# A change to a kernel

A Trainium2 kernel in raw Bass for eight cores. Each change is traced through the code before it is run; then its result is given, and at the end why.

## The inputs

From the reference program:

~~~python
D_MODEL = 1024
BATCH = 8
SEQ = 4096
DEPTH = 1
N_HEADS = 8
HEAD_DIM = 64
D_ATTN = N_HEADS * HEAD_DIM
BLOCK = 256
TOPK = 3
Q_CHUNK = 32
NUM_BUCKETS = 32
MAX_DISTANCE = 128
D_RNN = D_MODEL
RNN_BLOCKS = 16
RNN_BLOCK_DIM = D_RNN // RNN_BLOCKS
CONV_WIDTH = 4
LRU_C = 8.0
D_FF = 4 * D_MODEL
EPS = 1e-6
IN_SPLITS = (D_ATTN, D_ATTN, D_ATTN, D_RNN, D_RNN, D_MODEL, D_MODEL)
D_IN = sum(IN_SPLITS)
kernel_name = "hybrid_moba_rglru_gated_block"
def setup_inputs(seed: int = 0) -> dict:
    key = jax.random.key(seed)
    ks = jax.random.split(key, 20)
    L, D = DEPTH, D_MODEL
    nrm = lambda k, shape, s: jax.random.normal(k, shape, jnp.float32) * s
    u = jax.random.uniform(ks[13], (L, D_RNN), jnp.float32, minval=0.9, maxval=0.999)
    sa = u ** (1.0 / LRU_C)
    lam = jnp.log(sa) - jnp.log1p(-sa)
    return {
        "x": nrm(ks[0], (BATCH, SEQ, D), 1.0),
        "norm1_w": 1.0 + nrm(ks[1], (L, D), 0.02),
        "w_in": nrm(ks[2], (L, D, D_IN), D ** -0.5),
        "b_gate": nrm(ks[3], (L, 2, D), 0.1),
        "q_norm_w": 1.0 + nrm(ks[4], (L, HEAD_DIM), 0.02),
        "k_norm_w": 1.0 + nrm(ks[5], (L, HEAD_DIM), 0.02),
        "rel_bias": nrm(ks[6], (NUM_BUCKETS, N_HEADS), 0.2),
        "conv_w": nrm(ks[7], (L, CONV_WIDTH, D_RNN), CONV_WIDTH ** -0.5),
        "conv_b": nrm(ks[8], (L, D_RNN), 0.02),
        "w_rg_a": nrm(ks[9], (L, RNN_BLOCKS, RNN_BLOCK_DIM, RNN_BLOCK_DIM), RNN_BLOCK_DIM ** -0.5),
        "b_rg_a": nrm(ks[10], (L, D_RNN), 0.1),
        "w_rg_i": nrm(ks[11], (L, RNN_BLOCKS, RNN_BLOCK_DIM, RNN_BLOCK_DIM), RNN_BLOCK_DIM ** -0.5),
        "b_rg_i": nrm(ks[12], (L, D_RNN), 0.1),
        "lru_lambda": lam,
        "w_proj_attn": nrm(ks[14], (L, D_ATTN, D), D_ATTN ** -0.5),
        "w_proj_rnn": nrm(ks[15], (L, D_RNN, D), D_RNN ** -0.5),
        "w_out": nrm(ks[16], (L, D, D), D ** -0.5),
        "norm2_w": 1.0 + nrm(ks[17], (L, D), 0.02),
        "w_ff1": nrm(ks[18], (L, D, D_FF), D ** -0.5),
        "w_ff2": nrm(ks[19], (L, D_FF, D), D_FF ** -0.5),
    }
~~~

## The kernel

This version passes the check below. Parts that the changes do not touch are left out, as marked.

~~~python
import math
import contextlib
import numpy as np
import ml_dtypes
import concourse.bass as bass
import concourse.mybir as mybir
from concourse.bass_utils import run_bass_kernel_spmd
F32 = mybir.dt.float32
BF16 = mybir.dt.bfloat16
AF = mybir.ActivationFunctionType
ALU = mybir.AluOpType
AX = mybir.AxisListType
S, D, NH, DH = 4096, 1024, 8, 64
NT, CH, NCH, TPC = 32, 512, 8, 4
# ... lines 15 to 22 left out
    large = 16 + (np.log(nf / np.float32(16)) / np.float32(math.log(8.0)) * np.float32(16)).astype(np.int32)
    large = np.minimum(large, 31)
    return np.where(n < 16, n, large)
def _host_consts():
    c = {}
    c["c_identb"] = np.eye(128, dtype=np.float32).astype(ml_dtypes.bfloat16)
    G = np.zeros((33, 384), np.float32)
    for i in range(383):
        d = i - 127
        if d < 0:
            G[32, i] = 1.0
        else:
            b = int(_t5_bucket(np.array([d]))[0])
            G[b, i] += 1.0
            G[31, i] -= 1.0
    c["c_G"] = G
    E = np.zeros((16, S), np.float32)
    for nb in range(16):
        E[nb, nb * 256:(nb + 1) * 256] = 1.0
    packs = []
    for g in range(5):
        n = 512 * (g + 1) if g < 4 else S
        packs.append(np.concatenate([E[:, :n]] * (S // n) + [np.zeros((16, S % n), np.float32)], axis=1))
    c["c_E"] = np.stack(packs).astype(ml_dtypes.bfloat16)
    c["c_Jb"] = np.eye(128, dtype=np.float32)[::-1].astype(ml_dtypes.bfloat16).copy()
    neg1 = np.zeros((16, 16), np.float32)
    ownfix = np.full((16, 16), NEG, np.float32)
    for b in range(16):
        neg1[b, b:] = -1e9
        ownfix[b, b] = 0.0
    c["c_mtab"] = np.broadcast_to(np.concatenate([neg1.reshape(-1), ownfix.reshape(-1)])[None, :], (128, 512)).copy()
    return c
# ... lines 55 to 66 stand in the diff
    since = None
    fs = []
    for u in [(u[0], int(u[1]), int(u[2])) for u in seq]:
        kind, s, i = u
        if kind == "A":
            if y:
                out.append(y)
                y = None
            out.append(u)
            since = 0
            half = (s, i)
            continue
        out.append(u)
        if since is not None:
            since += 1
            if since == 1:
                out.append(("E",) + half)
            if since == (2 if half == (NCH - 1, 1) else 3):
                out.append(("Q",) + half)
                since = None
                fs = [("F", half[0], 4 * half[1] + j) for j in range(4)]
        if fs and kind in "XG":
            out.append(fs.pop(0))
        if y and (kind == "X" or (kind, i) == ("G", 4)):
            out.append(y)
            y = None
        if kind == "X":
            y = ("Y", s, i)
    assert len(fs) == 4
    return out
def c_plan():
    dense = []
    marks = {}
    unit_len = {"R": 16, "O": 8, "W1": 8, "W2": 16, "GA": 4, "NR": 4}
    def unit(kind, *key):
        dense.append((kind, key))
    def load(what, *key):
        dense.append(("ld", (what,) + key))
    slab = [0]
    def load_slab():
        if slab[0] < NCH * 16:
            load("wsl", slab[0])
            slab[0] += 1
    for dt in range(8):
        unit("O", 0, dt)
    load_slab()
    for m in range(8):
        unit("R", NCH - 1, m)
        if m in (3, 5, 7):
            load_slab()
    load("wpa")
    for c in range(NCH):
        for half in range(2):
            w1 = [("W1", (c, half, f)) for f in range(16)]
            w2 = [("W2", (c, half, dt)) for dt in range(8)]
            nx = half == 1 and c + 1 < NCH
            for f in range(16):
                if nx:
                    if f % 2 == 0 and f < 8:
                        load("x1", c + 1, f // 2)
                dense.append(w1[f])
                if f % 4 == 3:
                    load_slab()
                if nx and f % 2 == 0:
                    if f == 0:
                        marks[c + 1] = len(dense)
                    unit("GA", c + 1, f // 2)
                    if f // 2 + 2 < 8:
                        load("tr", c + 1, f // 2 + 2)
            if nx:
# ... lines 137 to 143 stand in the diff
                if dt % 2 == 1:
                    load_slab()
                if half == 0 and dt in (3, 4) and c + 1 < NCH:
                    load("tr", c + 1, dt - 3)
                if half == 1:
                    load("st", c, dt)
                    if nx and 1 <= dt < 5:
                        load("x1", c + 1, dt + 3)
    att = []
    pend = []
    for c in range(1, NCH):
        units = [(c, h, kt) for h in range(NH) for kt in range(4 * c + 4)]
        for i, (c_, h, kt) in enumerate(units):
            step = [("S", c, h, kt)]
            pend.append((c, h, kt))
            if len(pend) > 2:
                p = pend.pop(0)
                step.append(("AV",) + p)
                if p[2] == 4 * p[0] + 3:
                    step.append(("ON",) + p[:2])
            att.append(step)
            if c > 1 and i in (4, 6, 8, 10):
# ... lines 166 to 173 stand in the diff
                    att.append([("GM", c + 1, j // 2)])
                if j == 8:
                    att.append([("MT", c + 1, 3)])
    for p in list(pend):
        step = [("AV",) + p]
        if p[2] == 4 * p[0] + 3:
            step.append(("ON",) + p[:2])
        att.append(step)
    for qt in range(4):
        att.append([("FN", NCH - 1, qt)])
    total = sum(unit_len.get(k, 0) for k, _ in dense[:marks[NCH - 1]]) - 36
    out = []
    done = 0
    j = 0
    later = []
    START = 40
    LATE = {"W1": 5, "O": 5, "GA": 4, "R": 6}
    for kind, key in dense:
        if kind == "ld":
            out.append(("ld",) + key)
            continue
        n = unit_len[kind]
        i0 = 0
        for i in range(n):
            while j < len(att) and done >= START + (total - START) * j / len(att):
                if i > i0:
                    out.append(("mm", kind, key, i0, i))
                    i0 = i
                out += att[j]
                j += 1
            while later and later[0][0] <= done:
                if i > i0:
                    out.append(("mm", kind, key, i0, i))
# ... lines 207 to 212 stand in the diff
        out.append(("end", kind, key))
        if kind in LATE:
            later.append((done + (24 if kind == "O" and key[0] == 0 else LATE[kind]), ("post", kind, key)))
            later.sort(key=lambda a: a[0])
        if kind == "O":
            w = 19 if key[0] == 0 else 0
            later.append((done + w + 9, ("sum", kind, key)))
            if key[1] == 7:
                later.append((done + w + 18, ("NR", key[0])))
                later.append((done + w + 25, ("RS", key[0])))
                later += [(done + w + 28 + 2 * d2, ("HN", key[0], d2)) for d2 in range(8)]
            later.sort(key=lambda a: a[0])
    out += [a[1] for a in later]
    assert j == len(att)
    return out
def build_nc(counts=None):
    if counts is None:
        counts = {}
        program(counts)
    return program(counts)
def program(counts):
    nc = bass.Bass("TRN2", target_bir_lowering=False)
    def dt_in(name, shape, dt=F32):
        return nc.dram_tensor(name, list(shape), dt, kind="ExternalInput").ap()
    def scr(name, shape, dt):
        return nc.dram_tensor(name, list(shape), dt, kind="Internal").ap()
    x_d = dt_in("x", [S, D]).rearrange("(n p) d -> n p d", p=128)
    xT_d = dt_in("xT", [D, S])
    wqkv_d = dt_in("wqkv_p", [3, 128, 8 * 512])
    wr_d = dt_in("wr_p", [4, 4, 128, 8 * 256])
    wpr_d = dt_in("wpr_p", [4, 128, 8 * 256])
    wpa_d = dt_in("wpa_p", [128, 4 * D])
# ... lines 245 to 250 left out
    relb_d = dt_in("rel_bias", [32, NH])
# ... lines 252 to 258 left out
    scr_w = scr("scr_w", [NH, 384], BF16)
    q_s = scr("q_s", [NCH, 2, 128, 4, 256], BF16)
    k_s = scr("k_s", [NB, 128, 4, 256], BF16)
    v_s = scr("v_s", [128, NCH, NH, VW], BF16)
# ... lines 263 to 287 left out
    BT = at("BT", 4928, [NH, 256], BF16)
    stg = ring_at("stg", 4, 9024, [4, 512], F32, 8192)
    qc0 = at("qc0", 54528, [NH, CH], BF16)
    kc0 = at("kc0", 62720, [4, CH], BF16)
    vc0 = at("vc0", 66816, [NH, VW], BF16)
    PTa = ring_at("PTa", 4, 71424, [CH], BF16, 1024)
    otma = at("otma", 75520, [4, 512], BF16)
    hk2 = at("hk2", 79616, [NH, 256], BF16)
    rcpa = at("rcpa", 83712, [4], F32)
    tabx = at("tabx", 83776, [NH], F32)
# ... lines 298 to 320 left out
    vst = [at("vst0", 208128, [NH, VW], BF16), at("vst1", 86400, [NH, VW], BF16)]
# ... lines 322 to 345 left out
    sqt = ring_at("sqt", 2, 41792, [CH], F32, 2048)
    NX1 = 12
    x1T = ring_at("x1T", 4, 45952, [CH], F32, 2048) + ring_at("x1T_", 4, 140544, [CH], F32, 2048) + ring_at("x1T__", 4, 132352, [CH], F32, 2048)
    h2T = at("h2T", 54528, [8, CH], BF16)
    rs2 = at("rs2", 62720, [CH], F32)
    rl = [at("rl0", 64768, [CH], F32), at("rl1", 80640, [CH], F32)]
    qT = [at("qT0", 83200, [NH, CH], BF16), at("qT1", 115968, [NH, CH], BF16)]
# ... lines 353 to 360 left out
    gm = at("gm", 130816, [NH, 16], F32)
    m01 = at("m01", 131328, [NH, 16], F32)
    top8 = at("top8", 131840, [NH, 8], F32)
# ... lines 364 to 370 left out
    bankf = [b[:, :] for b in banks]
# ... lines 372 to 375 left out
    SHARED = {"s_mm": "q_mm", "av_mm": "k_mm", "w2_mm": "v_mm", "op_mm": "q_tr", "fin_tr": "k_tr", "w1_mm": "h_tr", "nr_mm": "nwb_mm", "gm_mm": "s0_mm", "mk_tr": "av0_mm",
              "pa_mm": "fin0_tr", "ex": "hcp", "relu": "vcp", "ln": "kev", "rs2": "xsq", "sqx": "sqq", "on": "on0", "rcp": "rcp0", "oT": "oT0", "bias": "bias0", "op_v": "hb",
              "pa_v": "redq", "x1_v": "mulq", "h2T": "mulk", "u_v": "redk", "mT_v": "qcp", "u_p": "rstd", "mT_p": "rsq", "ss_p": "rsk", "epsk": "epsq", "xeps": "epsq",
              "gm_v": "kme", "maskb": "redk", "mskT": "BT", "m01": "wrow", "top8": "qc0z", "ss": "qkw", "conv1": "conv0", "scan": "drive", "op_p": "epsq", "op_c": "xsq",
# ... lines 380 to 393 left out
    def up(name, *key, by=1):
        n = SHARED.get(name, name)
        now[n] = now.get(n, 0) + by
        counts[(name,) + key] = now[n]
        return sem(name), by
    def ev(name, *key):
        return sem(name), last.get((name,) + key, 1)
# ... lines 401 to 408 left out
    groups = [(c, h) for c in range(1, NCH) for h in range(0, NH, PACK(c))]
    groups_of = {(c, h + j): i for i, (c, h) in enumerate(groups) for j in range(PACK(c))}
    def sync_program(e):
# ... lines 412 to 445 left out
        def store_v(c):
            e.wait_ge(*ev("vcp", 4 * c + 3))
            e.dma_start(out=v_s[:, c], in_=vc0 if c == 0 else vst[c % 2]).then_inc(*up("v_st%d" % (c % 2), c, by=16))
# ... lines 449 to 455 left out
            e.dma_start(out=hTb[c % 3], in_=h_s.rearrange("t p a b -> p t a b")[:, c * TPC:(c + 1) * TPC]).then_inc(*up("hb_in%d" % (c % 3), c, by=16))
        for t in range(4, 8):
            load_x(t)
        for t in range(0, 5):
            store_h(t)
        store_k(1)
        store_k(3)
        store_v(0)
        for t in range(TPC, NT):
            if t + 4 < NT:
                load_x(t + 4)
            if t + 1 < NT:
                store_h(t + 1)
            if t % 2 == 0 and t > TPC:
                store_q(t - 1)
                store_k(t - 1)
            if t % TPC == 0 and t > TPC:
                store_v(t // TPC - 1)
            if t == 4:
                e.dma_start(out=tabx[0:32, :], in_=relb_d).then_inc(*up("tab_in", by=16))
                e.dma_start(out=Gs[0:33, :], in_=cG_d).then_inc(*up("tab_in", by=16))
                e.dma_start(out=Js, in_=cJ_d).then_inc(*up("tab_in", by=16))
            if t == 6:
                e.dma_start(out=pvec, in_=pvec_d.rearrange("p (t j) -> p t j", t=8, j=11)).then_inc(*up("vec_in", by=16))
                e.dma_start(out=nwc, in_=nwc_d).then_inc(*up("vec_in", by=16))
                e.dma_start(out=mtab, in_=cm_d.rearrange("p (a b c) -> p a b c", a=2, b=16, c=16)).then_inc(*up("vec_in", by=16))
            if t == 7:
                e.wait_ge(*ev("wrow"))
                e.dma_start(out=scr_w, in_=wrow[0:8, :]).then_inc(*up("scr_st", by=16))
                e.wait_ge(*ev("scr_st"))
                e.dma_start(out=hk2, in_=bass.AP(scr_w.tensor, 0, [[1, 128], [384, NH], [1, 256]])).then_inc(*up("hk_in", by=16))
            if t == 16:
# ... lines 488 to 496 stand in the diff
            n = c + 1
            if gi < 2 or min(groups[gi - 2][0], 4) != min(c, 4):
                e.dma_start(out=kTr[b][64:80, :], in_=cE_d[min(c, 4)]).then_inc(*up("kv_in%d" % b, "E", gi, by=16))
            for j in range(PACK(c)):
                r0 = ((h + j) % 2) * 64
                e.dma_start(out=kTr[b][0:64, j * n * 512:(j + 1) * n * 512].rearrange("p (b n) -> p b n", n=256),
                            in_=k_s.rearrange("b p a n -> p a b n")[r0:r0 + 64, (h + j) // 2, 0:2 * n]).then_inc(*up("kv_in%d" % b, gi, by=16))
        def load_v(gi):
            c, h = groups[gi]
            b = gi % 2
            n = c + 1
            for j in range(PACK(c)):
                e.dma_start(out=Vr[b][:, j * n * VW:(j + 1) * n * VW].rearrange("p (b n) -> p b n", b=n), in_=v_s[:, 0:n, h + j]).then_inc(*up("kv_in%d" % b, gi, by=16))
        def load_kv(gi):
            if gi >= len(groups):
                return
            if gi >= 2:
                pc, ph = groups[gi - 2]
                e.wait_ge(*ev("av_mm", pc, ph + PACK(pc) - 1, 4 * pc + 3))
            load_k(gi)
            load_v(gi)
        def load_q(c):
            s = c % 2
            if c > 2:
                e.wait_ge(*ev("s_mm", c - 2, NH - 1, 4 * c - 5))
            if c > 1:
                for b in range(2):
                    e.dma_start(out=qp[:, :, b * 256:(b + 1) * 256], in_=q_s[c, b]).then_inc(*up("qp_in", c, by=16))
            for h2 in range(2):
                for b in range(2):
                    e.dma_start(out=qT[s].rearrange("p (a e) n -> p a e n", e=2)[0:64, :, h2, b * 256:(b + 1) * 256],
# ... lines 528 to 530 left out
        for kind, s, i in BU:
            if kind == "G":
# ... lines 533 to 538 left out
            if kind == "R" and s == 0:
# ... lines 540 to 548 left out
            elif kind == "R":
# ... lines 550 to 552 left out
            if kind == "X" and i == 1 and s + 1 < NCH:
                load_h(s + 1)
            if s == NCH - 1 and (kind, i) == ("X", 4):
# ... lines 556 to 566 left out
            if s == NCH - 1 and (kind, i) == ("X", 6):
                e.wait_ge(*ev("ga_mm", s, 7))
                load_v(0)
            if s == NCH - 1 and (kind, i) == ("X", 7):
# ... lines 571 to 574 left out
            if (kind, s, i) == ("R", NCH - 2, 3):
                e.dma_start(out=wo[:, 4:8, :], in_=wpo_s[:, 8:12, :]).then_inc(*up("wo_in", by=16))
        def load_x1(c, dt):
# ... lines 578 to 580 left out
            e.dma_start(out=x1T[n % NX1], in_=xT_d[dt * 128:(dt + 1) * 128, c * CH:(c + 1) * CH]).then_inc(*up("x1_%d" % (n % NX1), "in", n, by=16))
# ... lines 582 to 585 left out
        for p in PLAN:
            what = p[0]
            if what == "end" and p[1] == "O" and p[2] == (0, 7):
# ... lines 589 to 600 left out
            if what == "MT" and p[2] == 3:
                c = p[1]
                e.wait_ge(*ev("mskT", c, 3))
                for h in range(NH):
                    e.dma_start(out=qT[c % 2][64:80, h, :], in_=mskT[h * 16:(h + 1) * 16, :]).then_inc(*up("mk_in%d" % (c % 2), c, by=16))
            if what == "ld":
# ... lines 607 to 639 left out
                if kind == "x1":
                    load_x1(p[2], p[3])
                if kind == "st":
# ... lines 643 to 645 left out
                    e.dma_start(out=outT_d[dt * 128:(dt + 1) * 128, c * CH:(c + 1) * CH], in_=x1T[n % NX1]).then_inc(*up("x1_%d" % (n % NX1), "st", n, by=16))
        for n in range(NCH * 8 - NX1, NCH * 8):
            e.wait_ge(*ev("x1_%d" % (n % NX1), "st", n))
    def tensor_program(e):
# ... lines 650 to 659 left out
        def h_tr(t):
            e.wait_ge(*ev("hb", t))
            take(0)
            for dt in range(8):
                m = e.transpose(out=bankb[0][:, dt * 128:(dt + 1) * 128], in_=hb[t % 2][:, dt * 128:(dt + 1) * 128], identity=identb)
            m.then_inc(*up("h_tr", t))
            free[0] = ("hcp", t)
        na = [0]
        where = {}
# ... lines 669 to 725 left out
        def fin0(qt):
            e.wait_ge(*ev("on0", NH - 1))
# ... lines 728 to 738 left out
        def X(s, ct):
# ... lines 740 to 752 left out
        def G(s, m_):
# ... lines 754 to 775 left out
        def A(s, g):
# ... lines 777 to 782 left out
                    take(b)
                    e.matmul(out=bankf[b], lhsT=wbd[j][:, ct, :], rhs=cvb[ct % 4], start=True, stop=True).then_inc(*up(what + "_mm", s, ct))
                    where[what, s, ct] = b
                    free[b] = (what, s, ct)
        def R(s, m_):
            p, o = m_ // 2, (m_ % 2) * 128
            b = bank()
            if s == 0 and m_ % 2 == 0:
                e.wait_ge(*ev("wgr_in%d" % p))
            take(b)
            for dt in range(8):
                m = e.matmul(out=bankf[b], lhsT=wgr[p][:, dt, o:o + 128], rhs=hTb[s % 3][:, :, dt, :], start=(dt == 0), stop=(dt == 7))
            m.then_inc(*up("rg_mm", s, m_))
            where["r", s, m_] = b
            free[b] = ("r_s", s, m_)
            b = bank()
            if m_ == 0:
                e.wait_ge(*ev("orn_p", s, 7))
            take(b)
            for kt in range(8):
                m = e.matmul(out=bankf[b], lhsT=wpr[p][:, kt, o:o + 128], rhs=orn[(8 * s + kt) % 16], start=(kt == 0), stop=(kt == 7))
            m.then_inc(*up("r_mm", s, m_))
            where["o", s, m_] = b
            free[b] = ("r_v", s, m_)
        h_tr(0)
        h_tr(1)
        qkv(0, 0)
        h_tr(2)
        qkv(1, 0)
        h_tr(3)
        qkv(2, 0)
        qkv(3, 0)
# ... lines 815 to 824 stand in the diff
            for _ in range(n):
                i = ns[0]
                ns[0] += 1
                if i < 32:
                    s0(*units[i])
                if 1 <= i <= 32:
                    av0(*units[i - 1])
                if 34 <= i < 38:
                    fin0(i - 34)
        for t in range(TPC, NT):
            qkv(t, 0)
            if t > TPC:
                qk_tr(t - 1, 0)
            if t + 1 < NT:
                h_tr(t + 1)
            if t >= 10:
                att0(1)
            qkv(t, 1)
            if t > TPC:
                qk_tr(t - 1, 1)
            qkv(t, 2)
            if t >= 10:
                att0(1)
            if t == 6:
                bias1()
            if t == 9:
                for g in range(4):
                    bias2(g)
            if t >= 28:
                X(0, t - 28)
        qk_tr(NT - 1, 0)
        qk_tr(NT - 1, 1)
        assert ns[0] >= 38
        for kind, s, i in BU:
            if kind == "X":
                X(s, i)
            if kind == "G":
                G(s, i)
            if kind == "A":
                A(s, i)
            if kind == "R":
                R(s, i)
# ... lines 867 to 871 left out
        for p in PLAN:
# ... lines 873 to 929 left out
            if what == "FN":
# ... lines 931 to 933 left out
                if qt == 0:
                    e.wait_ge(*ev("on", c, NH - 1))
# ... lines 936 to 952 left out
            kind, key, i0, i1 = p[1:]
            for i in range(i0, i1):
                if i == 0 or (kind == "R" and i == 8):
                    open_[kind, key] = DB[nd[0] % 3]
                    nd[0] += 1
                    take(open_[kind, key])
                b = open_[kind, key]
                if kind == "O":
                    c, dt = key
# ... lines 962 to 970 left out
                    rel = ("op_c" if (c, dt) < (0, 4) else "op_v", c, dt)
                if kind == "R":
                    s, m_ = key
# ... lines 974 to 986 left out
                if kind == "GA":
                    c, m_ = key
# ... lines 989 to 995 left out
                if kind == "W1":
                    c, half, f = key
# ... lines 998 to 1005 left out
                if kind == "W2":
                    c, half, dt = key
# ... lines 1008 to 1015 left out
                if fin:
                    m.then_inc(*up(*fin))
                    free[b] = rel
                    where[kind, key] = b
        return where
    def scalar_program(e, where):
        e.wait_ge(*ev("onesf"))
        e.activation(out=tmp8, in_=onesf[:, 0:8], func=AF.Square)
        def x_square(t):
# ... lines 1025 to 1027 left out
            e.activation(out=junk, in_=xs[t % 4], func=AF.Square, scale=D ** -0.5, accum_out=stat[:, t % 4:t % 4 + 1]).then_inc(*up("xsq", t))
        def h_copy(t):
            e.wait_ge(*ev("h_tr", t))
            if t >= NHT:
                e.wait_ge(*ev("h_st%d" % (t % NHT), t - NHT))
                e.wait_ge(*ev("v_mm", t - NHT))
            e.copy(out=hT[t % NHT], in_=bankb[0].rearrange("p (a b) -> p a b", a=8, b=128)).then_inc(*up("hcp", t))
        def qk_square(t, j):
# ... lines 1036 to 1038 left out
            e.activation(out=sq[j], in_=bankf[where[t, j]], func=AF.Square, scale=DH ** -0.5).then_inc(*up(("sqq", "sqk")[j], t))
# ... lines 1040 to 1053 left out
        def k_copy(t):
# ... lines 1055 to 1064 left out
            e.activation(out=dst, in_=bankb[7][:, 0:512].rearrange("p (a b) -> p a b", a=4, b=128), func=AF.Identity, scale=qkw).then_inc(*up("kev", t))
# ... lines 1066 to 1077 left out
        def x_evac(s, ct):
# ... lines 1079 to 1087 left out
            e.activation(out=cv[r], in_=bankf[b], func=AF.Identity, scale=pvec[:, ct, 3:4], bias=pvec[:, ct, 4:5]).then_inc(*up("cvi", s, ct))
# ... lines 1089 to 1094 left out
            e.activation(out=gq_at(s, ct), in_=bankf[where["gelu", s, ct]], func=AF.Gelu_apprx_tanh).then_inc(*up("gelu", s, ct))
        def gate_tanh(s, m):
            e.wait_ge(*ev("rg_mm", s, m))
            if s == 0 and m >= 4:
                e.wait_ge(*ev("mst_p", m - 4))
            elif s == 1 and m < 4:
                e.wait_ge(*ev("mst_p", m + 4))
            elif s == NCH - 1 and m >= 4:
                e.wait_ge(*ev("t2p_st%d" % (m % NT1), s, m - 4))
            elif s > 0:
                e.wait_ge(*ev("t2_st%d" % (m % NT1), *((s, m - 4) if m >= 4 else (s - 1, m + 4))))
            e.activation(out=t2[m % NT1], in_=bankf[where["r", s, m]], func=AF.Tanh, scale=0.5, bias=hbias[:, m, 3:4]).then_inc(*up("r_s", s, m))
        x_square(0)
        h_copy(0)
        x_square(1)
        w_cast(0)
        h_copy(1)
        x_square(2)
        x_square(3)
        qk_square(0, 0)
        h_copy(2)
        qk_square(1, 0)
        h_copy(3)
        w_cast(1)
        qk_square(2, 0)
        qk_square(3, 0)
        qk_square(0, 1)
        qk_square(1, 1)
        w_cast(2)
        qk_square(2, 1)
        x_square(4)
        qk_square(3, 1)
# ... lines 1127 to 1136 stand in the diff
            qk_square(t, 0)
            if t + 1 < NT:
                h_copy(t + 1)
            if t >= 10:
                exp0()
            qk_square(t, 1)
            if t > TPC:
                k_copy(t - 1)
            if t + 3 < NT:
                x_square(t + 3)
            v_copy(t)
            if t >= 10:
                exp0()
            if t == 8:
                e.wait_ge(*ev("vec_in"))
                e.activation(out=tmp8, in_=pvec[:, :, 7], func=AF.Exp, scale=-1.0).then_inc(*up("sp1"))
                e.wait_ge(*ev("sp1"))
                e.activation(out=tmp8, in_=tmp8, func=AF.Ln, bias=1.0).then_inc(*up("sp2"))
            if t >= 28:
                if t == 28:
                    e.wait_ge(*ev("s0_mm", NH - 1, 3))
                    e.wait_ge(*ev("hbias"))
                x_evac(0, t - 28)
                gelu(0, t - 28)
        k_copy(NT - 1)
        for kind, s, i in BU:
            if kind == "X":
                x_evac(s, i)
            if kind == "Y":
                gelu(s, i)
            if kind == "G":
                e.wait_ge(*ev("ga_mm", s, i))
                if (s, i) >= (0, 4):
                    e.wait_ge(*ev("t1_st%d" % (i % NT1), *((s, i - 4) if i >= 4 else (s - 1, i + 4))))
                e.activation(out=t1[i % NT1], in_=bankf[where["g", s, i]], func=AF.Tanh, scale=0.5, bias=hbias[:, i, 2:3]).then_inc(*up("g_s", s, i))
            if kind == "A":
                for ct in range(4 * i, 4 * i + 4):
# ... lines 1174 to 1179 left out
                    e.activation(out=rr[r], in_=bankf[where["ta", s, ct]], func=AF.Tanh, scale=0.5, bias=hbias[:, ct, 0:1]).then_inc(*up("ta", s, ct))
                    e.wait_ge(*ev("ti_mm", s, ct))
                    e.activation(out=ii[r], in_=bankf[where["ti", s, ct]], func=AF.Tanh, scale=0.5, bias=hbias[:, ct, 1:2]).then_inc(*up("ti", s, ct))
            if kind == "E":
                for ct in range(4 * i, 4 * i + 4):
                    e.wait_ge(*ev("ta", s, ct))
                    if (s, ct) == (0, 0):
                        e.wait_ge(*ev("v_st1", NCH - 1))
                    e.activation(out=aa[ct % 4], in_=rr[ct % 4], func=AF.Exp, scale=nsp[:, ct:ct + 1], bias=nsp[:, ct:ct + 1]).then_inc(*up("aa", s, ct))
            if kind == "Q":
                for ct in range(4 * i, 4 * i + 4):
                    e.wait_ge(*ev("rr_p", s, ct))
                    e.activation(out=rr[ct % 4], in_=rr[ct % 4], func=AF.Sqrt, scale=-0.25, bias=0.25).then_inc(*up("root", s, ct))
            if kind == "R":
                if (s, i) == (0, 0):
                    for b in range(2):
                        e.wait_ge(*ev("q_st%d" % b, 14 + b))
                        e.wait_ge(*ev("k_st%d" % b, 14 + b))
                gate_tanh(s, i)
        ns = 0
        for p in PLAN:
            if p[0] == "S":
                c, h, kt = p[1:]
                q0 = max(0, kt - 4 * c) * 128
                if kt >= 4 * c - 1:
                    e.wait_ge(*ev("bias", c, h, kt))
                else:
                    e.wait_ge(*ev("s_mm", c, h, kt))
                if ns >= 6:
                    e.wait_ge(*ev("av_mm", *S_UNITS[ns - 6]))
                e.activation(out=PT[ns % 6][:, 0:CH - q0], in_=bankf[where["S", c, h, kt]][:, 0:CH - q0], func=AF.Exp).then_inc(*up("ex", c, h, kt))
                ns += 1
# ... lines 1212 to 1223 stand in the diff
                e.wait_ge(*ev("w1_mm", c, half, f))
                n = (c * 2 + half) * 16 + f
                if n >= 2:
                    f2 = (n - 2) % 16
                    e.wait_ge(*ev("u_p" if f2 % 3 == 2 else "u_v", (n - 2) // 32, (n - 2) // 16 % 2, f2))
                e.activation(out=rl[n % 2], in_=bankf[where["W1", p[2]]], func=AF.Relu).then_inc(*up("relu", c, half, f))
            if p[0] == "post" and p[1] == "O":
                c, dt = p[2]
                e.wait_ge(*ev("op_p" if (c, dt) < (0, 4) else "op_v", c, dt))
                if dt == 0:
                    if c > 0:
                        e.wait_ge(*ev("nr_mm", c - 1))
                    dst = ss
                else:
                    if dt > 2:
                        e.wait_ge(*ev("ss_p", c, dt - 2))
                    elif c > 0:
                        e.wait_ge(*(ev("ss_p", c - 1, 6) if dt == 2 else ev("ss", c - 1, 7)))
                    dst = sqt[dt % 2]
                e.activation(out=dst, in_=x1T[(c * 8 + dt) % NX1], func=AF.Square, scale=D ** -0.5).then_inc(*up("sqx", c, dt))
            if p[0] == "RS":
                c = p[1]
                e.wait_ge(*ev("nr_mm", c))
                if c > 0:
                    e.wait_ge(*ev("h2T", c - 1, 7))
                e.activation(out=rs2, in_=bankf[where["nr", c]], func=AF.Ln, bias=EPS).then_inc(*up("ln", c))
                e.wait_ge(*ev("ln", c))
                e.activation(out=rs2, in_=rs2, func=AF.Exp, scale=-0.5).then_inc(*up("rs2", c))
    def vector_program(e, where):
        e.memset(ap=onesf, constant=1.0).then_inc(*up("onesf"))
        e.memset(ap=mhalf, constant=-0.5).then_inc(*up("mhalf"))
        e.memset(ap=kmBD.rearrange("p a b c -> p (a b c)"), constant=0.0).then_inc(*up("km0"))
# ... lines 1256 to 1260 left out
        def h_norm(t):
# ... lines 1262 to 1264 left out
            if t >= 2:
                e.wait_ge(*ev("h_tr", t - 2))
# ... lines 1267 to 1271 left out
        def red(t, j):
# ... lines 1273 to 1275 left out
            e.tensor_reduce(out=ssq[j][t % 2], in_=sq[j].rearrange("p (a b) -> p a b", a=8, b=64), axis=AX.X, op=ALU.add).then_inc(*up(("redq", "redk")[j], t))
# ... lines 1277 to 1296 left out
        def k_mean(t):
# ... lines 1298 to 1306 left out
            for h2 in range(2):
                r = slice(h2 * 64, (h2 + 1) * 64)
                e.scalar_tensor_tensor(out=kmBD[r, :, h2, nb], in0=s_[r], scalar=qkwm[r], in1=kms[r], op0=ALU.mult, op1=ALU.add).then_inc(*up("kme", t))
        na = [0]
        def att0():
            i = na[0]
            na[0] += 1
            if i < 32:
# ... lines 1315 to 1319 left out
                e.tensor_tensor(out=bankf[6][:, 0:nb_], in0=bankf[6][:, 0:nb_], in1=BT[:, h, 0:nb_], op=ALU.add).then_inc(*up("bias0", h, kt))
# ... lines 1321 to 1333 left out
        def conv(s, ct):
# ... lines 1335 to 1337 left out
            for j in range(3):
                e.scalar_tensor_tensor(out=cv[r], in0=xr[r][:, j:j + CH], scalar=pvec[:, ct, j:j + 1], in1=cv[r], op0=ALU.mult, op1=ALU.add).then_inc(*(up("conv%d" % j, s, ct) if j < 2 else up("conv_v", s, ct)))
                if j < 2:
                    e.wait_ge(*ev("conv%d" % j, s, ct))
        def gate_mul(s, m):
            e.wait_ge(*ev("r_s", s, m))
            e.wait_ge(*ev("r_mm", s, m))
            e.scalar_tensor_tensor(out=t2[m % NT1], in0=t2[m % NT1], scalar=1.0, in1=bankf[where["o", s, m]], op0=ALU.add, op1=ALU.mult).then_inc(*up("r_v", s, m))
# ... lines 1346 to 1415 left out
        def scan(s, i):
# ... lines 1417 to 1423 left out
            e.tensor_tensor_scan(out=ii[r], data0=aa[r], data1=rr[r], initial=hstate[:, i:i + 1], op0=ALU.mult, op1=ALU.add).then_inc(*up("scan", s, i))
# ... lines 1425 to 1427 left out
        for kind, s, i in BU:
            if kind == "X":
                conv(s, i)
            if (kind, s, i) == ("X", NCH - 1, 4):
                e.wait_ge(*ev("ga_mm", NCH - 1, 3))
                e.memset(ap=qT[1][64:80, :, :].rearrange("p a b -> p (a b)").bitcast(F32), constant=0.0).then_inc(*up("qz"))
            if kind == "G" and s == 0:
                e.wait_ge(*ev("g_s", s, i))
                e.wait_ge(*ev("pa0_mm", i))
                e.scalar_tensor_tensor(out=t1[i % NT1], in0=t1[i % NT1], scalar=1.0, in1=bankf[where["p", 0, i]], op0=ALU.add, op1=ALU.mult).then_inc(*up("pa0_v", i))
            if kind == "A":
                for ct in range(4 * i, 4 * i + 4):
# ... lines 1440 to 1442 left out
                    e.scalar_tensor_tensor(out=ii[r], in0=ii[r], scalar=1.0, in1=cv[r], op0=ALU.add, op1=ALU.mult).then_inc(*up("mid", s, ct))
# ... lines 1444 to 1449 left out
            if kind == "R":
                gate_mul(s, i)
        for p in PLAN:
            what = p[0]
            if what == "S":
                c, h, kt = p[1:]
                q0 = max(0, kt - 4 * c) * 128
                if kt >= 4 * c - 1:
# ... lines 1458 to 1460 left out
                    e.tensor_tensor(out=sl, in0=sl, in1=BT[:, h, b0:b0 + nb_], op=ALU.add).then_inc(*up("bias", c, h, kt))
            if what == "ON":
# ... lines 1463 to 1468 left out
                else:
                    e.wait_ge(*ev("on", c - 1, NH - 1))
# ... lines 1471 to 1475 left out
            if what == "GM":
# ... lines 1477 to 1483 left out
                e.tensor_tensor(out=gm, in0=bankf[where["gm", c, tl]][:, 0:128].rearrange("p (a b) -> p a b", a=8, b=16),
                                in1=mtab[:, 0, b, :].unsqueeze(1).to_broadcast([128, 8, 16]), op=ALU.add).then_inc(*up("gm_v", c, tl))
                e.wait_ge(*ev("gm_v", c, tl))
                for h in range(NH):
# ... lines 1488 to 1508 left out
            if what == "HN":
                c, d2 = p[1:]
                e.wait_ge(*ev("rs2", c))
                if c > 0:
                    e.wait_ge(*ev("w1_mm", c - 1, 1, 15))
                e.scalar_tensor_tensor(out=h2T[:, d2, :], in0=x1T[(c * 8 + d2) % NX1], scalar=nwc[:, d2:d2 + 1], in1=rs2, op0=ALU.mult, op1=ALU.mult).then_inc(*up("h2T", c, d2))
            if what == "end" and p[1] == "GA":
# ... lines 1516 to 1518 left out
                e.scalar_tensor_tensor(out=tr[m % 2], in0=tr[m % 2], scalar=1.0, in1=bankf[where["GA", p[2]]], op0=ALU.add, op1=ALU.mult).then_inc(*up("pa_v", c, m))
            if what == "post" and p[1] == "GA" and p[2][1] % 2 == 1:
# ... lines 1521 to 1523 left out
                e.tensor_tensor(out=mT[:, m, :], in0=tr[m % 2], in1=rmr[m % 2], op=ALU.add).then_inc(*up("mT_v", c, m))
            if what == "F":
                scan(*p[1:])
            if what == "end" and p[1] == "O" and p[2] >= (0, 4):
# ... lines 1528 to 1531 left out
                e.scalar_tensor_tensor(out=x1T[n % NX1], in0=bankf[where["O", p[2]]], scalar=0.5, in1=x1T[n % NX1], op0=ALU.mult, op1=ALU.add).then_inc(*up("op_v", c, dt))
            if what == "sum" and p[2][1] == 7:
# ... lines 1534 to 1536 left out
                e.tensor_tensor(out=ss, in0=ss, in1=sqt[dt % 2], op=ALU.add).then_inc(*up("ss", c, 7))
            if what == "post" and p[1] == "W1" and p[2][2] % 3 != 2:
# ... lines 1539 to 1543 left out
                e.tensor_tensor(out=uT[:, f, :], in0=rl[n % 2], in1=rl[n % 2], op=ALU.mult).then_inc(*up("u_v", c, half, f))
            if what == "end" and p[1] == "W2":
# ... lines 1546 to 1548 left out
                e.wait_ge(*(ev("op_p" if (c, dt) < (0, 4) else "op_v", c, dt) if half == 0 else ev("x1_v", c, 0, dt)))
                e.tensor_tensor(out=x1T[n % NX1], in0=bankf[where["W2", p[2]]], in1=x1T[n % NX1], op=ALU.add).then_inc(*up("x1_v", c, half, dt))
            if what == "post" and p[1] == "R":
                gate_mul(*p[2])
    def gpsimd_program(e, where):
        e.memset(ap=vc0.rearrange("p a b -> p (a b)"), constant=1.0).then_inc(*up("vones", 0))
        e.memset(ap=hist.rearrange("p a b -> p (a b)"), constant=0.0).then_inc(*up("hist0"))
        def x_rstd(t):
# ... lines 1557 to 1560 left out
            e.tensor_scalar(out=s_, in0=s_, scalar1=EPS, scalar2=None, op0=ALU.add).then_inc(*up("xeps", t))
# ... lines 1562 to 1565 left out
        def qk_rstd(t, j):
            s_ = ssq[j][t % 2]
            e.wait_ge(*ev(("redq", "redk")[j], t))
            e.tensor_scalar(out=s_, in0=s_, scalar1=EPS, scalar2=None, op0=ALU.add).then_inc(*up(("epsq", "epsk")[j], t))
# ... lines 1570 to 1609 left out
        def load(what, p):
            if what == "x":
                e.dma_start(out=wx[p], in_=k8(wr_d[0, p])).then_inc(*up("wxy_in%d" % p, by=16))
            if what == "y":
                e.dma_start(out=wy[p], in_=k8(wr_d[1, p])).then_inc(*up("wxy_in%d" % p, by=16))
            if what == "bd":
                for j in range(2):
                    e.dma_start(out=wbd[j], in_=k8(wbd_d[j])).then_inc(*up("wbd_in", by=16))
            if what == "ga":
                e.dma_start(out=wga[p], in_=k8(wr_d[2, p])).then_inc(*up("wga_in%d" % p, by=16))
            if what == "ps":
                e.dma_start(out=wps[p], in_=wpa_d.rearrange("p (k n) -> p k n", k=4)[:, :, p * 256:(p + 1) * 256]).then_inc(*up("wps_in%d" % (p // 2), by=16))
            if what == "gr":
                e.dma_start(out=wgr[p], in_=k8(wr_d[3, p])).then_inc(*up("wgr_in%d" % p, by=16))
                e.dma_start(out=wpr[p], in_=k8(wpr_d[p])).then_inc(*up("wgr_in%d" % p, by=16))
        for t in range(TPC, NT):
# ... lines 1626 to 1633 left out
            if t % 2 == 0 and loads:
                load(*loads.pop(0))
            if t >= 28:
# ... lines 1637 to 1640 left out
                if t == 28:
                    for b in range(2):
                        e.wait_ge(*ev("k_st%d" % b, b))
                    e.wait_ge(*ev("s0_mm", NH - 1, 3))
                conv_cast(0, t - 28)
            if t == 28:
                e.wait_ge(*ev("hb", 29))
                load("ga", 2)
                load("ga", 3)
            if t == 30:
                e.wait_ge(*ev("hb", NT - 1))
                load("ps", 0)
                load("ps", 1)
            if t == 31:
                e.wait_ge(*ev("h_tr", NT - 1))
                load("ps", 2)
                load("ps", 3)
# ... lines 1658 to 1667 left out
        nx = [(s, ct) for s in range(NCH) for ct in range(8)]
# ... lines 1669 to 1675 left out
        for kind, s, i in BU:
            if kind == "X":
                tail(s, i)
                if (s, i) != (NCH - 1, 7):
                    head(*nx[8 * s + i + 1])
                conv_cast(s, i)
            if kind == "G" and s == 0:
                if i == 0:
                    e.wait_ge(*ev("mulk", NT - 1))
                    e.wait_ge(*ev("k_tr", NT - 1))
                    e.wait_ge(*ev("v_mm", NT - 1))
                    for p in range(3):
                        load("gr", p)
            if kind == "E":
                for ct in range(4 * i, 4 * i + 4):
                    e.wait_ge(*ev("cap", s, ct))
                    e.tensor_tensor(out=rr[ct % 4], in0=aa[ct % 4], in1=aa[ct % 4], op=ALU.mult).then_inc(*up("rr_p", s, ct))
                if s == 1 and i == 0:
                    e.dma_start(out=wpo_s[:, 0:4, :], in_=wpa_d.rearrange("p (a b) -> p a b", a=4)).then_inc(*up("wpo0", by=16))
                elif s == 1:
                    e.dma_start(out=wpo_s[:, 4:12, :], in_=k8(wo_d)).then_inc(*up("wpo1", by=16))
                elif s > 1 and nw_[0] < 16:
                    w_store()
                    w_store()
            if kind == "F":
                merge(s, i)
                if (s, i) == (0, 7):
                    e.wait_ge(*ev("orn_p", 0, 7))
                    load("gr", 3)
            if kind == "R" and s == 0:
                e.wait_ge(*ev("r_v", 0, i))
                e.wait_ge(*ev("t1x_in%d" % (i % 2), i))
                if i >= 2:
                    e.wait_ge(*ev("mst_st%d" % (i % 2), i - 2))
                e.tensor_tensor(out=mst[i % 2], in0=t2[i % NT1], in1=t1x[i % 2], op=ALU.add).then_inc(*up("mst_p", i))
        for p in PLAN:
            if p[0] == "F":
                merge(*p[1:])
            if p[0] == "end" and p[1] == "O" and p[2][0] == 0 and p[2][1] < 4:
# ... lines 1715 to 1721 stand in the diff
                e.dma_start(out=rm_s[s, m], in_=t2[m % NT1]).then_inc(*up("t2p_st%d" % (m % NT1), s, m, by=16))
            if p[0] == "post" and p[1] == "W1" and p[2][2] % 3 == 2:
                c, half, f = p[2]
                n = (c * 2 + half) * 16 + f
                e.wait_ge(*ev("relu", c, half, f))
                if f == 2 and (c, half) != (0, 0):
                    e.wait_ge(*ev("w2_mm", *((c, 0) if half else (c - 1, 1)), 7))
                e.tensor_tensor(out=uT[:, f, :], in0=rl[n % 2], in1=rl[n % 2], op=ALU.mult).then_inc(*up("u_p", c, half, f))
            if p[0] == "post" and p[1] == "GA" and p[2][1] % 2 == 0:
                c, m = p[2]
                e.wait_ge(*ev("pa_v", c, m))
                e.wait_ge(*ev("op_mm", c - 1, 7))
                e.tensor_tensor(out=mT[:, m, :], in0=tr[m % 2], in1=rmr[m % 2], op=ALU.add).then_inc(*up("mT_p", c, m))
            if p[0] == "sum" and 1 <= p[2][1] < 7:
                c, dt = p[2]
                e.wait_ge(*ev("sqx", c, dt))
                e.wait_ge(*(ev("ss_p", c, dt - 1) if dt > 1 else ev("sqx", c, 0)))
                e.tensor_tensor(out=ss, in0=ss, in1=sqt[dt % 2], op=ALU.add).then_inc(*up("ss_p", c, dt))
    with nc.Block() as block:
        box = []
        @block.tensor
        def _(e):
            box.append(tensor_program(e))
        @block.sync
        def _(e):
            sync_program(e)
        @block.scalar
        def _(e):
            scalar_program(e, box[0])
        @block.vector
        def _(e):
            vector_program(e, box[0])
# ... lines 1754 to 1773 left out
    for half in range(2):
# ... lines 1775 to 1810 left out
~~~

## The check

Each version is built for the chip and then run in the instruction-level simulator with its race detector on. The run must end, and the outputs must be finite and agree with the reference within bounds. A version can fail by a data race, a semaphore race, a deadlock, NaN or inf, wrong values, a read of memory that it has not written, or a refusal by the build. The simulator fills memory that was never written with NaN and refuses most reads of bytes that still belong to an earlier tile.

## Change 1, to the kernel above

~~~diff
--- before.py
+++ after.py
@@ -55,12 +55,15 @@
 def PACK(c):
     return {1: 4, 2: 2, 3: 2}.get(c, 1)
 def b_units():
-    seq = ["G00", "G01", "G02", "A00", "G03", "X04", "G04", "G05", "X05", "X06", "X07", "G06", "G07", "A01", "X10", "G10"]
+    seq = ["G00", "G01", "G02", "A00", "G03", "X04", "G04", "G05", "X05", "X06", "X07", "G06", "G07", "G10", "G11", "A01", "X10", "X11"]
     for s in range(1, NCH):
-        seq += (["R%d5" % (s - 2), "X%d0" % s, "R%d6" % (s - 2), "G%d0" % s, "R%d7" % (s - 2)] if s > 1 else []) + ["X%d1" % s, "G%d1" % s, "X%d2" % s, "G%d2" % s, "X%d3" % s, "G%d3" % s, "G%d4" % s, "G%d5" % s]
-        seq += ["A%d0" % s, "R%d0" % (s - 1), "X%d4" % s, "R%d1" % (s - 1)]
-        seq += ["G%d6" % s, "X%d5" % s, "G%d7" % s, "X%d6" % s, "R%d2" % (s - 1), "X%d7" % s, "R%d3" % (s - 1), "R%d4" % (s - 1)]
-        seq += ["A%d1" % s]
+        if s == 1:
+            seq += ["X12", "G12", "X13", "G13", "G14", "G15", "G16", "G17"]
+        else:
+            seq += ["R%d5" % (s - 2), "X%d0" % s, "R%d6" % (s - 2), "G%d0" % s, "R%d7" % (s - 2), "X%d1" % s, "G%d1" % s, "X%d2" % s, "G%d2" % s, "X%d3" % s, "G%d3" % s, "G%d4" % s, "G%d5" % s]
+        seq += ["R%d0" % (s - 1), "A%d0" % s, "X%d4" % s, "R%d1" % (s - 1)]
+        seq += ["X%d5" % s, "X%d6" % s, "R%d2" % (s - 1), "X%d7" % s] if s == 1 else ["G%d6" % s, "X%d5" % s, "G%d7" % s, "X%d6" % s, "R%d2" % (s - 1), "X%d7" % s]
+        seq += ["R%d3" % (s - 1), "R%d4" % (s - 1), "A%d1" % s]
     seq += ["R%d%d" % (NCH - 2, m) for m in (5, 6, 7)]
     out = []
     y = None
@@ -137,7 +140,7 @@
                 for dt in range(4):
                     unit("O", c + 1, dt)
             for dt in range(8):
-                if nx and dt == 5:
+                if nx and dt == 4:
                     for d2 in range(4, 8):
                         unit("O", c + 1, d2)
                 dense.append(w2[dt])
@@ -166,8 +169,8 @@
                 att.append([("FN", c - 1, (i - 4) // 2)])
             if c + 1 < NCH and i == 3 * (4 * c + 4):
                 att.append([("QL", c + 1)])
-            if c + 1 < NCH and i >= (NH - 2) * (4 * c + 4) + 4:
-                j = i - (NH - 2) * (4 * c + 4) - 4
+            if c + 1 < NCH and i >= (NH - 3) * (4 * c + 4) + 4:
+                j = i - (NH - 3) * (4 * c + 4) - 4
                 if j % 2 == 0 and j // 2 < 4:
                     if j // 2 > 0:
                         att.append([("MT", c + 1, j // 2 - 1)])
@@ -207,6 +210,9 @@
                     i0 = i
                 out.append(later.pop(0)[1])
             done += 1
+            if kind == "R" and i == 7:
+                later.append((done + 2, ("half", kind, key)))
+                later.sort(key=lambda a: a[0])
         out.append(("mm", kind, key, i0, n))
         if kind == "O" and key < (0, 4):
             out.append(("F", NCH - 1, 4 + key[1]))
@@ -488,9 +494,9 @@
                 load_h(0)
             if t == 24:
                 load_h(1)
+        store_v(NCH - 1)
         store_q(NT - 1)
         store_k(NT - 1)
-        store_v(NCH - 1)
         def load_k(gi):
             c, h = groups[gi]
             b = gi % 2
@@ -815,10 +821,11 @@
         for t in range(4):
             qkv(t, 1)
             qk_tr(t, 0)
-        h_tr(4)
         for t in range(4):
             qkv(t, 2)
             qk_tr(t, 1)
+            if t == 1:
+                h_tr(4)
         units = [(h, kt) for h in range(NH) for kt in range(4)]
         ns = [0]
         def att0(n):
@@ -1127,10 +1134,9 @@
         for t in range(4):
             v_copy(t)
             k_copy(t)
-            if t == 0:
-                h_copy(4)
             if t == 1:
                 x_square(5)
+                h_copy(4)
             if t == 2:
                 x_square(6)
         for t in range(TPC, NT):
@@ -1212,12 +1218,12 @@
             if p[0] == "end" and p[1] == "O" and p[2][0] == 0 and p[2][1] < 4:
                 c, dt = p[2]
                 e.wait_ge(*ev("op_mm", c, dt))
-                if dt >= 2:
-                    e.wait_ge(*ev("op_p", c, dt - 2))
+                if dt == 3:
+                    e.wait_ge(*ev("op_p", c, 0))
                 else:
                     e.wait_ge(*ev("ti_mm", NCH - 1, 7))
-                e.activation(out=(rs2, rl[0])[dt % 2], in_=bankf[where["O", p[2]]], func=AF.Copy, scale=0.5).then_inc(*up("op_c", c, dt))
-            if p[0] == "end" and p[1] == "R":
+                e.activation(out=(rs2, rl[0], sqt[0], rs2)[dt], in_=bankf[where["O", p[2]]], func=AF.Copy, scale=0.5).then_inc(*up("op_c", c, dt))
+            if p[0] == "half" and p[1] == "R":
                 gate_tanh(*p[2])
             if p[0] == "end" and p[1] == "W1":
                 c, half, f = p[2]
@@ -1715,7 +1721,7 @@
                 c, dt = p[2]
                 e.wait_ge(*ev("op_c", c, dt))
                 e.wait_ge(*ev("x1_%d" % dt, "in", dt))
-                e.tensor_tensor(out=x1T[dt], in0=x1T[dt], in1=(rs2, rl[0])[dt % 2], op=ALU.add).then_inc(*up("op_p", c, dt))
+                e.tensor_tensor(out=x1T[dt], in0=x1T[dt], in1=(rs2, rl[0], sqt[0], rs2)[dt], op=ALU.add).then_inc(*up("op_p", c, dt))
             if p[0] == "post" and p[1] == "R":
                 s, m = p[2]
                 e.wait_ge(*ev("r_v", s, m))
~~~

### Trace

**Step 1. The hunks in order.**
- `b_units`: new order of G, X, A and R units for s = 0 and s = 1. For later s, `R(s-1)0` now precedes `A s 0`. The E, Q, F and Y insertions follow from it on every engine.
- `c_plan`: O(c+1, 4..7) is emitted at `dt == 4` instead of 5.
- `att`: the GM/MT start moves one head earlier (`NH - 3`).
- A new plan entry `("half", "R", key)` comes two matmuls after the first bank of R.
- Sync: `store_v(NCH - 1)` goes before the last `store_q` and `store_k`.
- Tensor: `h_tr(4)` moves into the `qkv(t, 2)` loop at t = 1.
- Scalar: `h_copy(4)` goes to t = 1, after `x_square(5)`.
- Scalar and gpsimd: op_c/op_p temporaries become `(rs2, rl[0], sqt[0], rs2)[dt]`. The op_p(0,0) wait moves from dt 2 to dt 3. `gate_tanh` runs at "half".

**Step 2. BU around s = 0.** The sequence holds `A00 G03 X04 G04 G05 X05 X06`. After A00 `since` is 0. G03 makes it 1 and appends E(0,0), X04 makes it 2, and G04 makes it 3, which appends Q(0,0) and fills `fs` with F00..F03. The line `if fs and kind in "XG"` pops F00 at G04 itself, F01 at G05, F02 at X05 and F03 at X06. All four come before A01.

After A01 the units are `X10 X11 X12 G12 X13 G13`. E comes at X10 and Q at X12, with F04 at X12, F05 at G12, F06 at X13 and F07 at G13. All four precede R00, whose second half reads `orn[(8*s+kt) % 16]`, so that order suits `ev("orn_p", 0, 7)`.

**Step 3. BU around A10.** The new pieces for s = 1 give `R00 A10 X14 R01 X15 X16 R02 X17 R03 R04 A11`. Counting: X14 makes `since` 1 and E(1,0) is appended. R01 makes it 2. X15 makes it 3, so Q(1,0) is appended and `fs` becomes F10..F13. F10 pops at X15, F11 at X16 and F12 at X17. R02, R03 and R04 are not in "XG". G16 and G17, which used to stand among these units, are now before A10. Y entries go straight into `out` and pop nothing.

So F13 is still in `fs` when A11 is reached. Does the A branch flush it? It flushes only `y`, appends the unit, sets `since = 0` and `half`, and continues. F13 stays pending.

**Step 4. Where F13 ends up.** After A11 comes R05, which makes `since` 1 and appends E(1,1). X20 makes it 2 and pops F13. R06 makes it 3, and only then does `fs = [...]` take F14..F17. So F13 is not lost and `assert len(fs) == 4` is not disturbed, but the order in `out` is A11, R05, E(1,1), X20, F13.

In the previous order A10 was followed by `R00 X14 R01 G16 X15 G17 X16`: Q came at R01, and F10..F13 came at G16, X15, G17 and X16, all before A11. The displacement is new.

**Step 5. What F13 needs and what A11 overwrites.** F13 is scan(1,3): `e.tensor_tensor_scan(out=ii[r], data0=aa[r], data1=rr[r], ...)`, followed by merge(1,3) on gpsimd. The E and Q lines index `aa` and `rr` by `ct % 4`, so ct 3 and ct 7 share slot 3. A11 covers ct 4..7: scalar writes `rr[r]` (ta) and `ii[r]` (ti) for ct 7, and vector runs `out=ii[r], in0=ii[r]` as mid(1,7).

Can vector reach F13 before A11's work? The vector BU loop is sequential, and VectorE's queue is strict FIFO by the Trainium skill's TensorE page. The scan for s = 1 is issued only from this loop, since PLAN adds F entries for NCH - 1 alone. Its dispatch line is left out, but it follows BU order. Thus mid(1,4..7) is issued before scan(1,3), and mid(1,7) must have ti(1,7) first.

**Step 6. The scalar side.** ta(1,7) overwrites the rr[3] that scan(1,3) still needs. The waits before it (lines 1174 to 1179) are left out. A kernel that passes under a race detector must order that overwrite after the previous user of slot 3, which is scan or merge (1,3). With such a wait keyed on ct - 4, scalar blocks at A11, ct 7, until scan(1,3) is done. Vector blocks at mid(1,7) until ti(1,7). Vector issues scan(1,3) only after that. The cycle is: scalar ta(1,7), vector scan(1,3), vector mid(1,7), scalar ti(1,7).

Does gpsimd break it? Its E(1,1) waits `ev("cap", s, ct)`, which also lies behind A11, and merge(1,3) comes later still. Nothing there frees slot 3. Were the hidden wait weaker, the alternative would be an overwrite of live rr[3], hence a race or wrong values.

**Step 7. The temporaries.** op_c dt 2 writes sqt[0], and gpsimd adds from sqt[0] under `ev("op_c", c, dt)`; both tuples match. The next writer, sqx(0,2), waits `op_p(0,2)`. dt 3 reuses rs2 after op_p(0,0), and RS rewrites rs2 only after nr_mm(0), behind sqx(0,3) and so op_p(0,3). The earlier owner of bytes 41792 to 43840 is in lines left out.

**Step 8. "half".** At i = 7 `done` has become the count after the eighth matmul, so the entry pops at i = 10, after rg_mm has been emitted. R takes three banks in rotation; R1's second bank waits r_s of R0, which is now earlier in the plan. gate_tanh(7,4) waits the store of R0, whose post entry stands before it. The printed lines show no cycle here.

**Step 9. The rest.** h_tr(4) and h_copy(4) move together, with h_copy(4) after v_copy(1) on scalar, and that v_copy needs only qkv(1,2), issued before h_tr(4). `store_v` waits `vcp` of the last tile, which does not depend on the stores now placed after it. The O and GM moves keep their keyed waits; no fault is visible in the printed part.

**Step 10. Weighing.** F13 behind A11 is fixed by program order on every schedule, and it is met in the middle of the second chunk, before any plan work. The likeliest first symptom is mutual waiting between scalar and vector; a race is possible only if the hidden A waits do not cover slot reuse. The forecast is a deadlock.

Verdict before the run: it deadlocks (chance of passing: 5 in 100).

### Result

The version deadlocked.

~~~text
DeadlockException: Deadlock detected!
simulate(): machine quiescent with 5 timeline(s) still parked — deadlock:
  Core 0: PL waits for DVE, DVE waits for ACT, ACT waits for PL.
  Core 0: PL is stuck at I-33049 (EventSemaphore, just before kernel.py:1716): r_v (Sem163) is 5 and must be >= 6. DVE I-28451 (TensorScalarPtr, kernel.py:1351) would add 1, but comes 13 instructions after I-28438, where DVE is stuck; 58 more instructions would add to it.
  Core 0: DVE is stuck at I-28438 (EventSemaphore, just before kernel.py:1449): ti (Sem151) is 12 and must be >= 13. ACT I-21712 (Activation, kernel.py:1188) would add 1, but comes 7 instructions after I-21705, where ACT is stuck; 51 more instructions would add to it.
  Core 0: ACT is stuck at I-21705 (EventSemaphore, just before kernel.py:1102): orn_p (Sem160) is 11 and must be >= 12. PL I-33074 (TensorTensor, kernel.py:1673) would add 1, but comes 25 instructions after I-33049, where PL is stuck; 52 more instructions would add to it.
  Core 0: SP is stuck at I-19523 (EventSemaphore, just before kernel.py:551): mst_p (Sem207) is 5 and must be >= 6. PL I-33052 (TensorTensor, kernel.py:1716) would add 1, but comes 3 instructions after I-33049, where PL is stuck; 2 more instructions would add to it.
  Core 0: PE is stuck at I-2866 (EventSemaphore, just before kernel.py:790): gelu (Sem137) is 15 and must be >= 16. ACT I-21706 (Activation, kernel.py:1102) would add 1, but comes 1 instruction after I-21705, where ACT is stuck; 48 more instructions would add to it.
~~~

## Trying a fix

Steps 3 to 5 found F13 behind A11. orn_p 12 is merge(1,3), ti 13 is ti(1,4) in A11, and r_v 6 is R05. ACT waits before gelu(1,7), whose Y entry A11 flushes, not at ta(1,7) as Step 6 supposed. Popping needs a fourth X or G unit before A11.

~~~diff
--- before.py
+++ after.py
@@ -59,9 +59,9 @@
     for s in range(1, NCH):
         if s == 1:
-            seq += ["X12", "G12", "X13", "G13", "G14", "G15", "G16", "G17"]
+            seq += ["X12", "G12", "X13", "G13", "G14", "G15", "G16"]
         else:
             seq += ["R%d5" % (s - 2), "X%d0" % s, "R%d6" % (s - 2), "G%d0" % s, "R%d7" % (s - 2), "X%d1" % s, "G%d1" % s, "X%d2" % s, "G%d2" % s, "X%d3" % s, "G%d3" % s, "G%d4" % s, "G%d5" % s]
         seq += ["R%d0" % (s - 1), "A%d0" % s, "X%d4" % s, "R%d1" % (s - 1)]
-        seq += ["X%d5" % s, "X%d6" % s, "R%d2" % (s - 1), "X%d7" % s] if s == 1 else ["G%d6" % s, "X%d5" % s, "G%d7" % s, "X%d6" % s, "R%d2" % (s - 1), "X%d7" % s]
+        seq += ["X%d5" % s, "G%d7" % s, "X%d6" % s, "R%d2" % (s - 1), "X%d7" % s] if s == 1 else ["G%d6" % s, "X%d5" % s, "G%d7" % s, "X%d6" % s, "R%d2" % (s - 1), "X%d7" % s]
         seq += ["R%d3" % (s - 1), "R%d4" % (s - 1), "A%d1" % s]
     seq += ["R%d%d" % (NCH - 2, m) for m in (5, 6, 7)]
~~~

Q(1,0) still comes at X15. F10 to F13 then pop at X15, G17, X16 and X17, so merge(1,3) precedes R03, Y17 and A11 on every engine. G17 keeps its place after G16 and before X16, as in the passing kernel. Later chunks keep four pops. What remains is a second fault that the deadlock hid: the new use of sqt[0] rests on an earlier owner in lines left out, and the plan changes have not been run yet. Chance of passing: 72 in 100.

The patched version deadlocked.

~~~text
DeadlockException: Deadlock detected!
simulate(): machine quiescent with 5 timeline(s) still parked — deadlock:
  Core 0: DVE waits for SP, SP waits for DVE.
  Core 0: DVE is stuck at I-30214 (EventSemaphore, just before kernel.py:1538): h_st3 (Sem197) is 128 and must be >= 144. SP I-19988 (DMACopy, kernel.py:587) would add 16, but comes 3 instructions after I-19985, where SP is stuck; 9 more instructions would add to it.
  Core 0: SP is stuck at I-19985 (EventSemaphore, just before kernel.py:652): mulq (Sem110) is 44 and must be >= 45. DVE I-30221 (TensorTensor, kernel.py:1556) would add 1, but comes 7 instructions after I-30214, where DVE is stuck; 115 more instructions would add to it.
[cut]
~~~

### A second try, on top of the first

The first fault is gone: the R and A units of chunk 1 completed and the stop is now in the plan loops, a fault the first one hid. VectorE waits for the 144th count of h_st3, which the DMA at line 587, in load_x1, adds. mulq carries x1_v after 32 tile counts, so its 45th count is the 13th x1_v, (0, 1, 4), which SP awaits for st(0, 4). The slot fits x1(1, 7), n = 15, slot 3. The change emits O(1, 4..7) at dt == 4, before w2[4], yet that load stands behind w2[4] and st(0, 4). So op_v(1, 7) precedes x1_v(0, 1, 4) on VectorE while SP needs them reversed. The message is cut after SP. A repair can put the load before the O units: its slot was freed by st(0, 3). Merely swapping it with st(0, 4) would leave it exposed to an MT wait between. Loads 4 to 6 already precede.

~~~diff
--- before.py
+++ after.py
@@ -142,4 +142,5 @@
             for dt in range(8):
                 if nx and dt == 4:
+                    load("x1", c + 1, 7)
                     for d2 in range(4, 8):
                         unit("O", c + 1, d2)
@@ -151,5 +152,5 @@
                 if half == 1:
                     load("st", c, dt)
-                    if nx and 1 <= dt < 5:
+                    if nx and 1 <= dt < 4:
                         load("x1", c + 1, dt + 3)
     att = []
~~~

The load of x1(c+1, 7) now follows st(c, 3) and precedes every O(c+1, 4..7), so SP reaches it without x1_v(c, 1, 4). Slot 3 still passes from st(0, 3) to n = 15, each load is emitted once, and the order per slot is unchanged. No matmul count moves. The remaining risk is another hidden fault: the earlier GM and MT entries, or the overlap of O with W2 in later chunks. The temporaries of op_c have now been passed by the run. Chance of passing: 80 in 100.

The patched version passed the check.

The run confirms both orders: the deferred scan before `A11`, and the x1 load before the O units that need it. The patch cures both faults, though it was not run on a chip. It gives up only G17's earlier place. The first try's hunks were not passed alone. That `h_st3` carries x1 slot 3, and which waits guard the load, was guessed from left-out lines; the message itself shows the store of `outT_d` waiting for `mulq`. The second try's remark on swapping the load with st(0, 4) is unproved: the `mskT` wait of MT is printed, but neither run shows an MT entry between the O units and that load, and the swap was not run.

## Why change 1 failed

`b_units` releases one pending F only at a unit that passes `if fs and kind in "XG"`, so four such units are needed from the one that fills `fs` to the next A unit. G16, X15, G17 and X16 protected these lines before the change.

The second fault is a broken order in `c_plan`. An O unit needs its x1 tile, so nothing that SP waits for ahead of the load may be work that VectorE does only after that unit. A load that stands before the unit in the plan, with only waits for earlier work ahead of it, keeps this rule. With the O units at `dt == 5` the load of x1(c+1, 7), emitted at dt 4, stood before them. The change moved the units and left the load behind.

Both rules come from the code: each engine walks the same list in order, and the waits between engines must not close a cycle. If every wait points backwards in the list there is none; a wait that points forwards is safe only while no chain of waits leads back to it. A chip would hang too (not run): the Trainium skill gives ACT, DVE and GpSimd strict FIFO queues.

The trace in hindsight. Steps 3 and 4 decided the first fault, a count that holds. The cycle in step 6 is not the one that the run met, and it rested on left-out waits.
- Step 6, "scalar blocks at A11, ct 7": ACT stopped earlier, at the gelu that `A11` flushes.
- Step 6, "Vector blocks at mid(1,7) until ti(1,7)": DVE stopped at ct 4 of `A11`.
- Step 6, "Does gpsimd break it?": gpsimd at R05 is a link of the cycle, which step 10, "mutual waiting between scalar and vector", leaves out too.

Step 3 noted that A flushes `y` but did not follow it to Y17. The race alternative in step 6 did not occur.

Step 9, "no fault is visible in the printed part", is false for the O move. The printed order of `load("st", c, dt)` and `load("x1", c + 1, dt + 3)` at dt 4, against O units at `dt == 4`, already showed the load coming too late, and the first try's run stopped there.

The other doubts of steps 7 to 9, `sqt[0]` and the "half" entry among them, are settled only for the simulator: the patched version keeps those lines and passed.

To carry over. When units that trigger deferred work are moved in a schedule list, recount the triggers between each pair of A units, since one too few pushes a deferred unit behind consumers that wait for it. Then list every flush at the boundary, here Y17, and follow its waits on each engine. When a consumer such as O moves earlier, check that the engine that issues its loads can still reach each of them without waiting for work that comes after the consumer. Keeping each load before the consumer in the list, behind waits for earlier work only, is the simple way.
